# A change to a kernel

A Trainium2 kernel in raw Bass for eight cores. Each change is traced through the code before it is run; then its result is given, and at the end why.

## The inputs

From the reference program:

~~~python
D_MODEL = 1024
BATCH = 1
SEQ = 512
DEPTH = 1
MEM_LEN = 256
MEM_HEADS = 4
MEM_HEAD_DIM = D_MODEL // 8
RET_HEADS = 4
RET_QK_DIM = D_MODEL // 8
RET_V_DIM = D_MODEL // 4
RET_CHUNK = 128
ROPE_BASE = 10000.0
POOL_WINDOWS = (2, 4, 8, 16)
POOL_GROUP = D_MODEL // 8
POOL_WIDTH = POOL_GROUP * len(POOL_WINDOWS)
FFN_HIDDEN = 4 * D_MODEL
N_BRANCHES = 3
EPS = 1e-6
RET_QK_W = RET_HEADS * RET_QK_DIM
RET_V_W = RET_HEADS * RET_V_DIM
MEM_Q_W = MEM_HEADS * MEM_HEAD_DIM
COL_SIZES = (RET_QK_W, RET_QK_W, RET_V_W, RET_V_W, POOL_WIDTH, MEM_Q_W, N_BRANCHES * D_MODEL)
COL_SPLITS = tuple(int(s) for s in np.cumsum(COL_SIZES)[:-1])
IN_PROJ_W = int(sum(COL_SIZES))
kernel_name = "hybrid_retention_pool_memory_encoder"
_drawn_inputs = setup_inputs
def setup_inputs(seed: int = 0) -> dict:
    key = jax.random.key(seed)
    ks = jax.random.split(key, 20)
    f32 = jnp.float32
    def dense(k, shape, fan_in):
        return jax.random.normal(k, shape, f32) * (fan_in ** -0.5)
    base = 1.0 - 2.0 ** (-5.0 - jnp.arange(RET_HEADS, dtype=f32))
    base_logit = jnp.log(base) - jnp.log1p(-base)
    decay_logit = base_logit[None, None, :] + 0.05 * jax.random.normal(ks[3], (DEPTH, 2, RET_HEADS), f32)
    return {
        "x": jax.random.normal(ks[0], (BATCH, SEQ, D_MODEL), f32),
        "mem": jax.random.normal(ks[1], (BATCH, MEM_LEN, D_MODEL), f32),
        "w_in": dense(ks[2], (DEPTH, D_MODEL, IN_PROJ_W), D_MODEL),
        "ret_decay_logit": decay_logit,
        "w_ret_o": dense(ks[4], (DEPTH, RET_V_W, D_MODEL), RET_V_W),
        "w_pool_grp": dense(ks[5], (DEPTH, len(POOL_WINDOWS), POOL_GROUP, POOL_GROUP), POOL_GROUP),
        "pool_scale": 1.0 + 0.1 * jax.random.normal(ks[6], (DEPTH, POOL_WIDTH), f32),
        "w_pool_o": dense(ks[7], (DEPTH, POOL_WIDTH, D_MODEL), POOL_WIDTH),
        "w_mem_kv": dense(ks[8], (DEPTH, D_MODEL, 2 * MEM_Q_W), D_MODEL),
        "w_mem_o": dense(ks[9], (DEPTH, MEM_Q_W, D_MODEL), MEM_Q_W),
        "w_out": dense(ks[10], (DEPTH, D_MODEL, D_MODEL), D_MODEL),
        "w_ff1": dense(ks[11], (DEPTH, D_MODEL, FFN_HIDDEN), D_MODEL),
        "w_ff2": dense(ks[12], (DEPTH, FFN_HIDDEN, D_MODEL), FFN_HIDDEN),
        "norm1_g": 1.0 + 0.05 * jax.random.normal(ks[13], (DEPTH, D_MODEL), f32),
        "norm2_g": 1.0 + 0.05 * jax.random.normal(ks[14], (DEPTH, D_MODEL), f32),
        "mem_norm_g": 1.0 + 0.05 * jax.random.normal(ks[15], (D_MODEL,), f32),
        "final_norm_g": 1.0 + 0.05 * jax.random.normal(ks[16], (D_MODEL,), f32),
    }
def setup_inputs(seed=0):
    import zlib
    import numpy as np
    out = dict(_drawn_inputs(seed))
    spreads = {}
    factors = {'mem_norm_g': 8.0, 'pool_scale': 4.135, 'norm2_g': 3.112}
    for name, (base, spread) in spreads.items():
        noise = np.random.default_rng([zlib.crc32(name.encode()), seed]).standard_normal(out[name].shape)
        drawn = base * np.exp(spread * noise) if base else spread * noise
        out[name] = __import__('jax').numpy.asarray(drawn.astype(out[name].dtype))
    for name, factor in factors.items():
        out[name] = (out[name] * factor).astype(out[name].dtype)
    return out
~~~

## The kernel

This version passes the check below. Parts that the changes do not touch are left out, as marked.

~~~python
from contextlib import ExitStack
import numpy as np
import concourse.bass as bass
from concourse import mybir
FP32 = mybir.dt.float32
FP32R = mybir.dt.float32r
ALU = mybir.AluOpType
ACT = mybir.ActivationFunctionType
AX = mybir.AxisListType
CORES = 8
P = 128
D = 1024
S = 512
TOK = S // CORES
KD = D // P
TT = S // P
M = 256
MT = M // P
HEADS = 4
VD = 256
HALF = D // 2
POOL_WINDOWS = (2, 4, 8, 16)
HALO = max(POOL_WINDOWS) // 2
NEAR = TOK + 2 * HALO
OWN = slice(HALO, HALO + TOK)
HIDDEN = 4 * D
FF_GROUPS = HIDDEN // D
EPS = 1e-6
QK_SCALE = float(P) ** -0.5
BLOCK = 2048
RING = 10
CHUNKS = 3
KB = 1024
SBUF_BASE, SBUF_END = 16512, 229344
STAGES, BLOCKS = {}, 0
# ... lines 36 to 38 left out
    STAGES[_name] = (BLOCKS, _count)
    BLOCKS += _count
BANK_USES = ([f"xt{t}{c}" for t in range(TT) for c in range(2)] + [f"k{i}" for i in range(HEADS)]
             + ["own", "qm", "gate_r", "qmT"] + [f"mt{t}{c}" for t in range(MT) for c in range(2)] + ["gate_p"]
             + [f"mk{i}" for i in range(HEADS)] + ["sT0", "sT1", "pool", "ms", "gate_m", "g"]
             + [f"G{q}" for q in range(4)] + ["eT", "mix", "vx", "vy", "yT"] + [f"am{q}" for q in range(4)]
             + ["o_pool", "retT", "ax", "ay", "o_ret", "attT", "o_mem0", "o_mem1", "mrgT0", "out0", "mrgT1", "out1", "x1T0",
# ... lines 46 to 48 left out
BANK_OF = {name: (n % 8, n // 8) for n, name in enumerate(BANK_USES)}
KEY_STAGES = ("k", "mk")
BY_BLOCKS = {"vx": "v", "vy": "v", "ax": "mv", "ay": "mv", "o_mem1": "o_mem", "out1": "out"}
KEY_BLOCKS = [n for stage in KEY_STAGES for n in range(STAGES[stage][0], sum(STAGES[stage]))]
def used_count(n):
    return n + 1 - sum(b <= n for b in KEY_BLOCKS)
def encoder_kernel(nc, x_rot, x_half, mem, stream, params, ident_d, cos_d, sin_d, dist_d, band_d, pair_d,
                   grp_d, gain_rows_d, sel_d, out):
    ctx = ExitStack()
    with ctx:
        top = [SBUF_BASE]
        def at(name, offset, width, dtype=FP32, parts=P):
            assert offset + 4 * width <= SBUF_END, name
            return nc.alloc_sbuf_tensor_at(name, [parts, width], dtype, offset=offset)
        def sb(name, width, dtype=FP32, parts=P):
            offset = -(-top[0] // 32) * 32
            top[0] = offset + 4 * width
            return at(name, offset, width, dtype, parts)
        def region(kb):
            here = [top[0]]
            top[0] += kb * KB
            end = top[0]
            def placed(name, width, dtype=FP32, parts=P):
                offset, here[0] = here[0], here[0] + 4 * width
                assert here[0] <= end, name
                return at(name, offset, width, dtype, parts)
            def again():
                here[0] = end - kb * KB
            return placed, again
        def sem(name):
            return ctx.enter_context(nc.semaphore(name))
        def tiles(t, width):
            return t[:, :].rearrange("p (k s) -> p k s", s=width)
        def r32(ap):
            return ap.bitcast(FP32)
        ring = [sb(f"ring{s}", BLOCK) for s in range(RING)]
        placed, again = region(16)
        x_nat = tiles(placed("x_nat", TT * D), D)
# ... lines 87 to 90 left out
        placed, again = region(32)
# ... lines 92 to 94 left out
        again()
        hidT = [placed(f"hidT{g}", S) for g in range(FF_GROUPS)]
        retT, mrgT, h2T, attT = placed("retT", S), placed("mrgT", S), placed("h2T", S), placed("attT", 256)
        xh, x1, x2, x2g, y = (placed(n, S) for n in ("xh", "x1", "x2", "x2g", "y"))
        relu = [placed(f"relu{b}", S) for b in range(2)]
        gain_f = placed("gain_f", S)
        placed, again = region(8)
# ... lines 102 to 104 left out
        placed, again = region(8)
        kT = tiles(placed("kT", HEADS * S), S)
        again()
        GT = tiles(placed("GT", KD * 256), 256)
        wk_hi, wk_lo = sb("wk_hi", CHUNKS * S, FP32R), sb("wk_lo", CHUNKS * S, FP32R)
        sT_hi, sT_lo = wk_hi[:, 0:2 * S], wk_lo[:, 0:2 * S]
        aT_hi, aT_lo = wk_hi[:, 2 * S:3 * S], wk_lo[:, 2 * S:3 * S]
        placed, again = region(26)
        cos, sin = placed("cos", S), placed("sin", S)
        dist, far, near = (placed(n, TT * TOK) for n in ("dist", "far", "near"))
        swapped = [placed(f"swapped{b}", S) for b in range(2)]
        k_cos, k_sin = placed("k_cos", S), [placed(f"k_sin{b}", S) for b in range(2)]
        mem_squares = placed("mem_squares", D)[:, :]
        qm_nat = placed("qm_nat", S)
        q_swap, q_cos, q_sin = (placed(n, HEADS * TOK) for n in ("q_swap", "q_cos", "q_sin"))
        again()
        pool_nat, expo, scores = placed("pool_nat", S), placed("expo", S), placed("scores", 2 * S)
        mixT, swish, o_nat, att_nat = placed("mixT", 256), placed("swish", S), placed("o_nat", S), placed("att_nat", 256)
        gain_rows, sel = placed("gain_rows", S, parts=2), placed("sel", P, parts=2)
        mkT = tiles(sb("mkT", HEADS * M), M)
        placed, again = region(4)
# ... lines 126 to 130 left out
        band, yT, grp = sb("band", 4 * TOK), sb("yT", 4 * TOK), sb("grp", 4 * P)
        sig = {b: sb(f"sig_{b}", S) for b in ("r", "p", "m")}
        ident, pair = sb("ident", P), sb("pair", P)
        par = sb("params", 3 * KD + 4 + 2 * HEADS)
        g1, g_mem, g2 = (par[:, KD * j:KD * (j + 1)] for j in range(3))
        pscale, logit = par[:, 3 * KD:3 * KD + 4], par[:, 3 * KD + 4:]
        tiny = sb
        ssq, msq, rms = tiny("ssq", 8), tiny("msq", 8), tiny("rms", 8)
        score_div, score_scale, own_rms = tiny("score_div", TT), tiny("score_scale", TT), tiny("own_rms", 2)
# ... lines 140 to 146 left out
        bank = [ctx.enter_context(nc.psum_tensor(f"bank{b}", [P, S], FP32)) for b in range(8)]
        raw_in = [sem(f"raw_in{s}") for s in range(RING)]
        rows_in = [sem(f"rows_in{s}") for s in range(TT + MT)]
        params_in, ident_in, rope_in, dist_in = sem("params_in"), sem("ident_in"), sem("rope_in"), sem("dist_in")
        late_in, stored = sem("late_in"), sem("stored")
        tail_in, final_in = sem("tail_in"), sem("final_in")
        block_used, keys_done, mem_keys_done = sem("block_used"), sem("keys_done"), sem("mem_keys_done")
# ... lines 154 to 159 left out
        squares_summed, msq_set, rms_set, normed = (sem(n) for n in ("squares_summed", "msq_set", "rms_set", "normed"))
        score_scale_set, own_set, rms_clear = sem("score_scale_set"), sem("own_set"), sem("rms_clear")
# ... lines 162 to 164 left out
        halves_swapped, sin_done, kT_ready = sem("halves_swapped"), sem("sin_done"), sem("kT_ready")
# ... lines 166 to 180 left out
        def psum(name):
            return bank[BANK_OF[name][0]]
        def free_sem(name):
            return bank_free[BANK_OF[name][0]]
        def full(name):
            stage = BY_BLOCKS.get(name, name)
            if stage in STAGES:
                first, count = STAGES[stage]
                return block_used, used_count(first + count - 1)
            if name[0] == "k":
                return keys_done, int(name[1]) + 1
            if name[:2] == "mk":
                return mem_keys_done, int(name[2]) + 1
            b = BANK_OF[name][0]
            counted = [u for u in BANK_USES if BANK_OF[u][0] == b and u not in STAGES and u not in BY_BLOCKS
                       and u[0] != "k" and u[:2] != "mk"]
            return bank_full[b], counted.index(name) + 1
        def by_gain(gain, k0, k1, width):
            return gain[:, k0:k1].unsqueeze(2).broadcast_to([P, k1 - k0, width])
        block = ctx.enter_context(nc.Block())
        @block.sync
        def _(sp):
            def load_blocks(stage):
                first, count = STAGES[stage]
                for n in range(first, first + count):
                    if n >= RING:
                        old = n - RING
                        if old in KEY_BLOCKS:
                            sp.wait_ge(chunks_split, 4 * (KEY_BLOCKS.index(old) + 1))
                        else:
                            sp.wait_ge(block_used, used_count(old))
                    whole = D if n == BLOCKS - 1 else BLOCK
                    sp.dma_start(ring[n % RING][:, 0:whole], stream[n][:, 0:whole]).then_inc(raw_in[n % RING], 16)
                    if whole < BLOCK:
                        sp.dma_start(ring[n % RING][:, whole:], stream[n][:, whole:]).then_inc(tail_in, 16)
            for t in range(TT):
                sp.dma_start(x_nat[:, t, :], x_rot[t * P:(t + 1) * P, :]).then_inc(rows_in[t], 16)
            load_blocks("k")
            sp.dma_start(dist[:, :], dist_d).then_inc(dist_in, 16)
            sp.dma_start(cos[0:P // 2, :], cos_d).then_inc(rope_in, 16)
            sp.dma_start(sin[P // 2:P, :], sin_d).then_inc(rope_in, 16)
            load_blocks("qm")
            for t in range(MT):
                sp.dma_start(mem_nat[:, t, :], mem[t * P:(t + 1) * P, :]).then_inc(rows_in[TT + t], 16)
            for dst, src in ((band[0:NEAR, :], band_d), (grp[:, :], grp_d), (pair[:, :], pair_d)):
                sp.dma_start(dst, src).then_inc(late_in, 16)
            for stage in list(STAGES)[2:]:
                if stage == "out":
                    sp.wait_ge(GT_ready, 4)
                    for dst, src in ((xh[:, :], x_half), (gain_rows[:, :], gain_rows_d), (sel[:, :], sel_d)):
                        sp.dma_start(dst, src).then_inc(final_in, 16)
                load_blocks(stage)
            for c in range(2):
                cols = slice(c * HALF // 2, (c + 1) * HALF // 2)
                sp.wait_ge(y_ready[c], 1)
                sp.dma_start(out[:, cols], y[:, cols]).then_inc(stored, 16)
            sp.wait_ge(stored, 32)
        LATE, FINAL = 3 * 16, 3 * 16
        def chunk_free(q):
            if q % KD == KD - 1:
                return keys_done, HEADS
            return chunk_used, q + 1 - q // KD
        @block.tensor
        def _(pe):
            def open_bank(name):
                b, uses = BANK_OF[name]
                if uses:
                    pe.wait_ge(bank_free[b], uses)
            def block_in(n):
                pe.wait_ge(raw_in[n % RING], 16 * (n // RING + 1))
                return ring[n % RING]
            def project(stage, lhs, blocks=None):
                first, count = STAGES[stage]
                dst = psum(stage)
                for b in range(count) if blocks is None else blocks:
                    if b == 0:
                        open_bank(stage)
                    w = block_in(first + b)
                    for kk in range(2):
                        k = 2 * b + kk
                        if first + b == BLOCKS - 1 and kk:
                            pe.wait_ge(tail_in, 16)
                        for half in range(2):
                            c = kk * D + half * HALF
                            last = pe.matmul(dst[half * TOK:(half + 1) * TOK, :], lhs(k), w[:, c:c + HALF],
                                             start=k == 0, stop=k == 2 * count - 1)
                    last.then_inc(block_used, 1)
# ... lines 268 to 284 left out
            def transpose_halves(name, src, first, tiles):
                open_bank(name)
                for c in range(tiles):
                    cols = slice((first + c) * P, (first + c + 1) * P)
                    last = pe.transpose(psum(name)[:, c * P:(c + 1) * P], src[:, cols], ident[:, :])
                last.then_inc(full(name)[0], 1)
            def halves_of(tile):
                return lambda j: tile[:, j * TOK:(j + 1) * TOK]
            def own(k):
                return hN[:, k, OWN]
            def three(dst, wh, wl, xh, xl, first, last):
                pe.matmul(dst, wh, xh, start=first, stop=False)
                pe.matmul(dst, wh, xl, start=False, stop=False)
                return pe.matmul(dst, wl, xh, start=False, stop=last)
            def keys(stage, x_hi, x_lo, width, done):
                for i in range(HEADS):
                    open_bank(f"{stage}{i}")
                for k in range(KD):
                    q = KEY_STAGES.index(stage) * KD + k
                    pe.wait_ge(chunks_split, q + 1)
                    for i in range(HEADS):
                        c = (q % CHUNKS) * S + i * P
                        last = three(psum(f"{stage}{i}")[:, 0:width], wk_hi[:, c:c + P], wk_lo[:, c:c + P],
                                     x_hi[:, k, :], x_lo[:, k, :], k == 0, k == KD - 1)
                        if k == KD - 1:
                            last.then_inc(done, 1)
                    if k < KD - 1:
                        last.then_inc(chunk_used, 1)
            def values(stage, uses, lhs, width):
# ... lines 314 to 317 left out
                for b in range(count):
# ... lines 319 to 326 left out
                    last.then_inc(block_used, 1)
            def turn_rows(kind, t, rows, rows_sem, count):
                pe.wait_ge(rows_sem, count)
                for c in range(2):
                    name = f"{kind}{t}{c}"
                    open_bank(name)
                    for j in range(4):
                        f = (4 * c + j) * P
                        last = pe.transpose(psum(name)[:, j * P:(j + 1) * P], rows[:, t, f:f + P], ident[:, :])
                    last.then_inc(full(name)[0], 1)
            pe.wait_ge(ident_in, 16)
            for t in range(TT):
                turn_rows("xt", t, x_nat, rows_in[t], 16)
            pe.wait_ge(hT_ready, 2 * TT)
            keys("k", hT_hi, hT_lo, S, keys_done)
            pe.wait_ge(rms_set, 1)
            open_bank("own")
            for half in range(2):
                last = pe.matmul(psum("own")[half * TOK:(half + 1) * TOK, 0:2], ident[:, OWN], rms[:, 0:2],
                                 start=True, stop=True)
            last.then_inc(full("own")[0], 1)
            pe.wait_ge(near_ready, 1)
            project("qm", own)
            project("gate_r", own)
# ... lines 351 to 354 left out
            project("gate_p", own)
            pe.wait_ge(memT_ready, 2 * MT)
            keys("mk", memT_hi, memT_lo, M, mem_keys_done)
            pe.wait_ge(kT_ready, HEADS)
# ... lines 359 to 437 left out
            def am_head(k, head):
                c = (head % 2) * P + (head // 2) * TOK
                return amT[:, k, c:c + TOK]
# ... lines 441 to 447 left out
            def att_head(head):
                return attT[:, (head % 2) * P + (head // 2) * TOK:(head % 2) * P + (head // 2 + 1) * TOK]
            for part in range(2):
                project_part("o_mem", att_head, part)
            def turn_merged(part):
                pe.wait_ge(merged, part + 1)
                transpose_halves(f"mrgT{part}", sig["r"], 2 * part, 2)
# ... lines 455 to 462 left out
            for part in range(2):
                pe.wait_ge(x1_ready, part + 1)
                transpose_halves(f"x1T{part}", x1, 2 * part, 2)
            for c in range(2):
                pe.wait_ge(h2T_ready, c + 1)
                project("ff1_0", halves_of(h2T), (2 * c, 2 * c + 1))
            pe.wait_ge(x1_squared, 1)
            open_bank("norm2")
            pe.matmul(psum("norm2")[:, 0:2], pair[:, :], ssq2[:, :], start=True, stop=True)\
                .then_inc(full("norm2")[0], 1)
            def turn_hidden(g):
                pe.wait_ge(relu_set, g + 1)
                transpose_halves(f"hidT{g}", relu[g % 2], 0, 4)
            project("ff1_1", halves_of(h2T), (0, 1))
            turn_hidden(0)
            project("ff1_1", halves_of(h2T), (2, 3))
            pe.wait_ge(final_in, FINAL)
            open_bank("gain_f")
            pe.matmul(psum("gain_f")[:, :], sel[:, :], gain_rows[:, :], start=True, stop=True)\
# ... lines 482 to 488 left out
            def hidden(k):
                return halves_of(hidT[k // KD])(k % KD)
# ... lines 491 to 500 left out
            last.then_inc(full("norm_f")[0], 1)
        @block.scalar
        def _(act):
            act.dma_start(ident[:, :], ident_d).then_inc(ident_in, 16)
            act.dma_start(par[:, :], params).then_inc(params_in, 16)
            act.wait_ge(consts_set, 1)
            act.activation(warm[:, :], minus_half[:, :], ACT.Square)
            def square_rows(s, rows):
                act.wait_ge(rows_in[s], 16)
                if s:
                    act.wait_ge(squares_summed, s)
                act.activation(junk[:, :], rows, ACT.Square, accum_out=ssq[:, s:s + 1]).then_inc(squares_summed, 1)
            def sigmoid(dst, name):
                act.wait_ge(*full(name))
                act.activation(dst[:, :], psum(name)[:, :], ACT.Sigmoid, scale=own_rms[:, 0:1]).then_inc(sig_set, 1)
            def round_turned(name, dst):
                act.wait_ge(*full(name))
                act.activation(dst, psum(name)[:, :].rearrange("p (k n) -> p k n", n=P), ACT.Copy)\
                    .then_inc(turned_rounded, 1)
            def round_x(t):
                for c in range(2):
                    round_turned(f"xt{t}{c}", hT_hi[:, 4 * c:4 * c + 4, t * P:(t + 1) * P])
            def round_chunk(q, gain):
                n, k = KEY_BLOCKS[q // 4], q % KD
                act.wait_ge(raw_in[n % RING], 16 * (n // RING + 1))
                if q >= CHUNKS:
                    act.wait_ge(*chunk_free(q - CHUNKS))
                act.activation(wk_hi[:, (q % CHUNKS) * S:(q % CHUNKS + 1) * S],
                               ring[n % RING][:, (q % 4) * S:(q % 4 + 1) * S], ACT.Copy, scale=gain[:, k:k + 1])\
                    .then_inc(chunk_rounded, 1)
            def round_rows(dst, src):
                act.activation(dst, src, ACT.Copy).then_inc(rows_rounded, 1)
# ... lines 533 to 551 left out
            for i in range(HEADS):
# ... lines 553 to 556 left out
                act.activation(dst[0:half, :], src[half:P, :], ACT.Copy)
                act.activation(dst[half:P, :], src[0:half, :], ACT.Copy).then_inc(halves_swapped, 1)
            act.wait_ge(keys_done, HEADS)
            act.wait_ge(near_ready, 1)
            for t in range(TT):
                round_rows(row_hi[:, t, :], x_nat[:, t, :])
            act.wait_ge(*full("qm"))
            act.wait_ge(own_set, 1)
            act.activation(qm_nat[:, :], psum("qm")[:, :], ACT.Copy, scale=own_rms[:, 0:1]).then_inc(qm_copied, 1)
            act.wait_ge(qm_copied, 1)
            act.sem_inc(free_sem("qm"), 1)
            sigmoid(sig["r"], "gate_r")
            act.wait_ge(*full("qmT"))
            turned = psum("qmT")[:, :].rearrange("p (h c n) -> p h c n", c=2, n=TOK)
            swap = q_swap[:, :].rearrange("p (h n) -> p h n", n=TOK)
# ... lines 572 to 618 left out
            def square_hidden(g):
                act.wait_ge(*full(f"hidT{g}"))
                act.activation(hidT[g][:, :], psum(f"hidT{g}")[:, :], ACT.Square).then_inc(hidT_ready, 1)
# ... lines 622 to 637 left out
        def _(dve):
            steps = [0]
            def link(ins):
                ins.then_inc(vec_step, 1)
                steps[0] += 1
                dve.wait_ge(vec_step, steps[0])
            def mean_square(s):
                dve.tensor_scalar(msq[:, s:s + 1], ssq[:, s:s + 1], 1.0 / D, EPS, ALU.mult, ALU.add)\
                    .then_inc(msq_set, 1)
            def norm_rows(s, rows):
                dve.wait_ge(rms_set, s - TT + 2)
                dve.tensor_scalar(rows, rows, rms[:, s:s + 1], None, ALU.mult).then_inc(normed, 1)
            def gained(name, dst, gain, k0, k1, width):
                dve.wait_ge(*full(name))
                return dve.tensor_tensor(dst, psum(name)[:, 0:(k1 - k0) * width]
                                         .rearrange("p (k n) -> p k n", n=width),
                                         by_gain(gain, k0, k1, width), ALU.mult)
            def rest_of_turned(name, count, dst, hi):
                dve.wait_ge(turned_rounded, count)
                return dve.tensor_tensor(dst, psum(name)[:, :].rearrange("p (k n) -> p k n", n=P), r32(hi),
                                         ALU.subtract)
            def rest_of_x(t):
                for c in range(2):
                    name = f"xt{t}{c}"
                    tile = (slice(None), slice(4 * c, 4 * c + 4), slice(t * P, (t + 1) * P))
                    rest_of_turned(name, 2 * t + c + 1, hT_lo[tile], hT_hi[tile]).then_inc(free_sem(name), 1)
            def rest_of_chunk(q, gain):
                n, k, c = KEY_BLOCKS[q // 4], q % KD, slice((q % CHUNKS) * S, (q % CHUNKS + 1) * S)
                dve.wait_ge(chunk_rounded, q + 1)
                dve.scalar_tensor_tensor(out=wk_lo[:, c], in0=ring[n % RING][:, (q % 4) * S:(q % 4 + 1) * S],
                                         scalar=gain[:, k:k + 1], in1=r32(wk_hi[:, c]), op0=ALU.mult,
                                         op1=ALU.subtract).then_inc(chunks_split, 1)
            def rest_of_rows(s, dst, src, hi):
                dve.wait_ge(rows_rounded, s + 1)
                dve.tensor_tensor(dst, src, r32(hi), ALU.subtract).then_inc(rows_split, 1)
# ... lines 673 to 705 left out
                                          op0=ALU.mult, op1=ALU.add))
            for q in range(CHUNKS, 6):
                rest_of_chunk(q, g1)
            dve.wait_ge(dist_in, 16)
            dve.wait_ge(squares_summed, TT)
            link(dve.tensor_scalar(score_div[:, :], ssq[:, 0:TT], 1.0 / (D * QK_SCALE), EPS / QK_SCALE,
                                   ALU.mult, ALU.add))
# ... lines 713 to 732 left out
            for i in range(HEADS):
                name = f"k{i}"
                dve.wait_ge(halves_swapped, i + 1)
                if i:
                    dve.wait_ge(kT_ready, i)
                dve.tensor_tensor(k_cos[:, :], psum(name)[:, :], cos[:, :], ALU.mult).then_inc(free_sem(name), 1)
                dve.wait_ge(free_sem(name), BANK_OF[name][1] + 1)
                dve.wait_ge(sin_done, i + 1)
                dve.tensor_tensor(kT[:, i, :], k_cos[:, :], k_sin[i % 2][:, :], ALU.add).then_inc(kT_ready, 1)
            dve.wait_ge(*full("own"))
            dve.tensor_scalar(own_rms[:, :], psum("own")[:, 0:2], 1.0, None, ALU.mult).then_inc(own_set, 1)
            dve.wait_ge(own_set, 1)
            dve.sem_inc(free_sem("own"), 1)
            for t in range(TT):
                rest_of_rows(t, row_lo[:, t, :], x_nat[:, t, :], row_hi[:, t, :])
            dve.wait_ge(sig_set, 1)
            dve.sem_inc(free_sem("gate_r"), 1)
# ... lines 750 to 752 left out
            dve.tensor_tensor(q_cos_h, turned[:, :, 0, :], cos[:, OWN].unsqueeze(1).broadcast_to([P, HEADS, TOK]),
                              ALU.mult).then_inc(free_sem("qmT"), 1)
            dve.wait_ge(free_sem("qmT"), BANK_OF["qmT"][1] + 1)
            dve.wait_ge(q_sin_done, 1)
# ... lines 757 to 786 left out
            dve.sem_inc(free_sem("gate_p"), 1)
# ... lines 788 to 801 left out
            def pair_of_tiles(name, dst, q, gain, ready):
                gained(name, dst[:, 2 * q:2 * q + 2, :], gain, 2 * q, 2 * q + 2, 256).then_inc(ready, 1)
                dve.wait_ge(ready, q + 1)
                dve.sem_inc(free_sem(name), 1)
# ... lines 806 to 864 left out
            for n, c in enumerate(parts):
# ... lines 866 to 868 left out
                    .then_inc(free_sem(name), 1)
                dve.wait_ge(free_sem(name), BANK_OF[name][1] + 1)
                dve.tensor_tensor(sig["r"][:, c], sig["m"][:, c], sig["p"][:, c], ALU.add).then_inc(merged, 1)
            dve.wait_ge(final_in, FINAL)
            for n, c in enumerate(parts):
                dve.wait_ge(*full(f"out{n}"))
                dve.tensor_tensor(x1[:, c], psum(f"out{n}")[:, 0:HALF // 2], xh[:, c], ALU.add).then_inc(x1_ready, 1)
            for c in range(2):
                gained(f"x1T{c}", tiles(h2T, TOK)[:, 4 * c:4 * c + 4, :], g2, 4 * c, 4 * c + 4, TOK)\
# ... lines 878 to 882 left out
            def relu_group(g):
                name = f"ff1_{g}"
                dve.wait_ge(*full(name))
                if g >= 2:
                    dve.wait_ge(*full(f"hidT{g - 2}"))
                dve.tensor_scalar(relu[g % 2][:, :], psum(name)[:, :], 0.0, None, ALU.max).then_inc(relu_set, 1)
                dve.wait_ge(relu_set, g + 1)
                dve.sem_inc(free_sem(name), 1)
# ... lines 891 to 908 left out
            dve.wait_ge(x2_ready, 2)
            dve.tensor_tensor(x2g[:, parts[1]], x2[:, parts[1]], gain_f[:, parts[1]], ALU.mult).then_inc(x2g_set, 1)
            dve.wait_ge(*full("norm_f"))
            dve.tensor_scalar(ms_f[:, :], psum("norm_f")[:, 0:2], 1.0 / D, EPS, ALU.mult, ALU.add).then_inc(ms_f_set, 1)
            dve.wait_ge(rms_f_set, 1)
            dve.wait_ge(x2_squared, 2)
            dve.scalar_tensor_tensor(out=y[:, parts[0]], in0=x2[:, parts[0]], scalar=rms_f[:, 0:1],
                                     in1=gain_f[:, parts[0]], op0=ALU.mult, op1=ALU.mult).then_inc(y_ready[0], 1)
        @block.gpsimd
        def _(pool):
            pool.memset(minus_half[:, :], -0.5).then_inc(consts_set, 1)
            pool.wait_ge(consts_set, 1)
            def inv_sqrt(dst, src, width):
                return pool.tensor_tensor(dst, src, minus_half[:, 0:width], ALU.pow)
            pool.wait_ge(rms_clear, 1)
            for n, s in enumerate((0, TT, TT + 1)):
                pool.wait_ge(msq_set, n + 1)
                inv_sqrt(rms[:, s:s + 1], msq[:, s:s + 1], 1).then_inc(rms_set, 1)
            pool.wait_ge(rope_set, 2)
            for i in range(HEADS):
                pool.wait_ge(halves_swapped, i + 1)
                if i >= 2:
                    pool.wait_ge(kT_ready, i - 1)
                pool.tensor_tensor(k_sin[i % 2][:, :], swapped[i % 2][:, :], sin[:, :], ALU.mult).then_inc(sin_done, 1)
            pool.wait_ge(q_swapped, 1)
            pool.tensor_tensor(q_sin[:, :].rearrange("p (h n) -> p h n", n=TOK),
                               q_swap[:, :].rearrange("p (h n) -> p h n", n=TOK),
                               sin[:, OWN].unsqueeze(1).broadcast_to([P, HEADS, TOK]), ALU.mult)\
                .then_inc(q_sin_done, 1)
            pool.wait_ge(var_set, 1)
            inv_sqrt(ret_rstd[:, :], ret_var[:, :], 2).then_inc(rstd_set, 1)
            pool.wait_ge(ms_f_set, 1)
            inv_sqrt(rms_f[:, :], ms_f[:, :], 2).then_inc(rms_f_set, 1)
def rotated_rows(core):
    return (np.arange(S) + core * TOK - HALO) % S
def shape_tables(core):
    f32 = np.float32
    pos = rotated_rows(core)
    own = core * TOK + np.arange(TOK)
    inv = (f32(10000.0) ** (-np.arange(0, P, 2, dtype=f32) / f32(P))).astype(f32)
    angle = (pos.astype(f32)[None, :] * inv[:, None]).astype(f32)
    cos, sin = np.cos(angle).astype(f32), np.sin(angle).astype(f32)
    distance = (own[None, :] - pos[:, None]).reshape(TT, P, TOK).transpose(1, 0, 2).reshape(P, TT * TOK)
    band = np.zeros((NEAR, len(POOL_WINDOWS), TOK), f32)
    for g, w in enumerate(POOL_WINDOWS):
        for n in range(TOK):
            lo, hi = max(own[n] - w // 2, 0), min(own[n] + w // 2, S)
            rows = np.arange(lo, hi) - core * TOK + HALO
            band[rows, g, n] += f32(1.0) / f32(hi - lo)
            band[n + HALO, g, n] -= f32(1.0)
    part = np.arange(P)
    return {
        "identity": np.eye(P, dtype=f32),
        "cos_table": cos,
        "sin_table": sin,
        "distance": distance.astype(f32),
        "band": band.reshape(NEAR, -1),
        "pair": (part[:, None] % TOK == part[None, :] % TOK).astype(f32),
        "select": (part[None, :] // TOK == np.arange(2)[:, None]).astype(f32),
    }
def blocks_of(w):
    k, cols = w.shape[0] // P, w.shape[1]
    per = BLOCK // cols
    return w.reshape(k // per, per, P, cols).transpose(0, 2, 1, 3).reshape(k // per, P, BLOCK)
def by_halves(w):
    return w.reshape(-1, 2, KD // 2, P, w.shape[1]).transpose(0, 2, 1, 3, 4).reshape(w.shape)
def weight_stream(w_in, w_ret_o, w_pool_o, w_mem_kv, w_mem_o, w_out, w_ff1, w_ff2):
    w = w_in[0]
    q, k, v, g = w[:, 0:512], w[:, 512:1024], w[:, 1024:2048], w[:, 2048:3072]
    pool, mq, gates = w[:, 3072:3584], w[:, 3584:4096], w[:, 4096:]
    parts = {"k": k, "qm": np.concatenate([q, mq], axis=1), "gate_r": gates[:, 0:D], "gate_p": gates[:, D:2 * D],
             "gate_m": gates[:, 2 * D:], "mk": w_mem_kv[0][:, 0:512], "mv": w_mem_kv[0][:, 512:], "pool": pool,
             "g": g, "v": v, "o_pool": w_pool_o[0], "o_mem": w_mem_o[0], "o_ret": by_halves(w_ret_o[0]),
             "out": by_halves(w_out[0]), "ff2": by_halves(w_ff2[0])}
    for j in range(FF_GROUPS):
        parts[f"ff1_{j}"] = by_halves(w_ff1[0][:, j * D:(j + 1) * D])
    return np.ascontiguousarray(np.concatenate([blocks_of(parts[s]) for s in STAGES]))
def kernel(x, mem, w_in, ret_decay_logit, w_ret_o, w_pool_grp, pool_scale, w_pool_o, w_mem_kv, w_mem_o, w_out,
           w_ff1, w_ff2, norm1_g, norm2_g, mem_norm_g, final_norm_g):
    from concourse.bass_utils import run_bass_kernel_spmd
    def by_tile(gain):
        return gain.reshape(-1, P).T
    g2 = norm2_g[0].reshape(2, KD // 2, P).transpose(2, 1, 0).reshape(P, KD)
    params = np.ascontiguousarray(np.concatenate(
        [by_tile(norm1_g[0]), by_tile(mem_norm_g), g2, by_tile(pool_scale[0]),
         np.broadcast_to(ret_decay_logit[0].reshape(1, 2 * HEADS), (P, 2 * HEADS))], axis=1))
    shared = {
        "mem": np.ascontiguousarray(mem[0]),
        "stream": weight_stream(w_in, w_ret_o, w_pool_o, w_mem_kv, w_mem_o, w_out, w_ff1, w_ff2),
        "params": params,
        "grp": np.ascontiguousarray(w_pool_grp[0].transpose(1, 0, 2).reshape(P, 4 * P)),
        "gain_rows": np.ascontiguousarray(final_norm_g.reshape(2, HALF)),
    }
    in_maps = []
    for core in range(CORES):
        own = x[0, core * TOK:(core + 1) * TOK]
        in_maps.append({
            "x_rot": np.ascontiguousarray(x[0][rotated_rows(core)]),
            "x_half": np.ascontiguousarray(own.reshape(TOK, 2, HALF).transpose(1, 0, 2).reshape(P, HALF)),
            **shared, **shape_tables(core)})
    nc = bass.Bass("TRN2", target_bir_lowering=False)
    ap = {name: nc.dram_tensor(f"in_{name}", a.shape, FP32, kind="ExternalInput").ap()
          for name, a in in_maps[0].items()}
    out = nc.dram_tensor("out", (P, HALF), FP32, kind="ExternalOutput").ap()
    encoder_kernel(nc, ap["x_rot"], ap["x_half"], ap["mem"], ap["stream"], ap["params"], ap["identity"],
                   ap["cos_table"], ap["sin_table"], ap["distance"], ap["band"], ap["pair"], ap["grp"],
                   ap["gain_rows"], ap["select"], out)
    result = run_bass_kernel_spmd(nc, [{f"in_{n}": a for n, a in m.items()} for m in in_maps],
                                  core_ids=list(range(CORES)))
    rows = [result.results[c]["out"].reshape(2, TOK, HALF).transpose(1, 0, 2).reshape(TOK, D) for c in range(CORES)]
    return np.concatenate(rows)[None]
~~~

## The check

Each version is built for the chip and then run in the instruction-level simulator with its race detector on. The run must end, and the outputs must be finite and agree with the reference within bounds. A version can fail by a data race, a semaphore race, a deadlock, NaN or inf, wrong values, a read of memory that it has not written, or a refusal by the build. The simulator fills memory that was never written with NaN and refuses most reads of bytes that still belong to an earlier tile.

## Change 1, to the kernel above

~~~diff
--- before.py
+++ after.py
@@ -22,7 +22,7 @@
 POOL_WINDOWS = (2, 4, 8, 16)
 HALO = max(POOL_WINDOWS) // 2
 NEAR = TOK + 2 * HALO
-OWN = slice(HALO, HALO + TOK)
+OWN = slice(0, TOK)
 HIDDEN = 4 * D
 FF_GROUPS = HIDDEN // D
 EPS = 1e-6
@@ -39,7 +39,7 @@
     STAGES[_name] = (BLOCKS, _count)
     BLOCKS += _count
 BANK_USES = ([f"xt{t}{c}" for t in range(TT) for c in range(2)] + [f"k{i}" for i in range(HEADS)]
-             + ["own", "qm", "gate_r", "qmT"] + [f"mt{t}{c}" for t in range(MT) for c in range(2)] + ["gate_p"]
+             + ["qm", "gate_r", "qmT"] + [f"mt{t}{c}" for t in range(MT) for c in range(2)] + ["gate_p"]
              + [f"mk{i}" for i in range(HEADS)] + ["sT0", "sT1", "pool", "ms", "gate_m", "g"]
              + [f"G{q}" for q in range(4)] + ["eT", "mix", "vx", "vy", "yT"] + [f"am{q}" for q in range(4)]
              + ["o_pool", "retT", "ax", "ay", "o_ret", "attT", "o_mem0", "o_mem1", "mrgT0", "out0", "mrgT1", "out1", "x1T0",
@@ -52,7 +52,7 @@
 KEY_BLOCKS = [n for stage in KEY_STAGES for n in range(STAGES[stage][0], sum(STAGES[stage]))]
 def used_count(n):
     return n + 1 - sum(b <= n for b in KEY_BLOCKS)
-def encoder_kernel(nc, x_rot, x_half, mem, stream, params, ident_d, cos_d, sin_d, dist_d, band_d, pair_d,
+def encoder_kernel(nc, x_rot, mem, stream, params, cos_d, sin_d, band_d,
                    grp_d, gain_rows_d, sel_d, out):
     ctx = ExitStack()
     with ctx:
@@ -95,7 +95,7 @@
         again()
         hidT = [placed(f"hidT{g}", S) for g in range(FF_GROUPS)]
         retT, mrgT, h2T, attT = placed("retT", S), placed("mrgT", S), placed("h2T", S), placed("attT", 256)
-        xh, x1, x2, x2g, y = (placed(n, S) for n in ("xh", "x1", "x2", "x2g", "y"))
+        x1, x2, x2g, y = (placed(n, S) for n in ("x1", "x2", "x2g", "y"))
         relu = [placed(f"relu{b}", S) for b in range(2)]
         gain_f = placed("gain_f", S)
         placed, again = region(8)
@@ -109,13 +109,13 @@
         wk_hi, wk_lo = sb("wk_hi", CHUNKS * S, FP32R), sb("wk_lo", CHUNKS * S, FP32R)
         sT_hi, sT_lo = wk_hi[:, 0:2 * S], wk_lo[:, 0:2 * S]
         aT_hi, aT_lo = wk_hi[:, 2 * S:3 * S], wk_lo[:, 2 * S:3 * S]
-        placed, again = region(26)
+        placed, again = region(24)
         cos, sin = placed("cos", S), placed("sin", S)
         dist, far, near = (placed(n, TT * TOK) for n in ("dist", "far", "near"))
         swapped = [placed(f"swapped{b}", S) for b in range(2)]
-        k_cos, k_sin = placed("k_cos", S), [placed(f"k_sin{b}", S) for b in range(2)]
+        k_sin = [placed(f"k_sin{b}", S) for b in range(2)]
         mem_squares = placed("mem_squares", D)[:, :]
-        qm_nat = placed("qm_nat", S)
+        steps_off = qm_nat = placed("qm_nat", S)
         q_swap, q_cos, q_sin = (placed(n, HEADS * TOK) for n in ("q_swap", "q_cos", "q_sin"))
         again()
         pool_nat, expo, scores = placed("pool_nat", S), placed("expo", S), placed("scores", 2 * S)
@@ -131,9 +131,11 @@
         band, yT, grp = sb("band", 4 * TOK), sb("yT", 4 * TOK), sb("grp", 4 * P)
         sig = {b: sb(f"sig_{b}", S) for b in ("r", "p", "m")}
         ident, pair = sb("ident", P), sb("pair", P)
-        par = sb("params", 3 * KD + 4 + 2 * HEADS)
+        xh = sb("xh", S)
+        par = sb("params", 3 * KD + 4 + 2 * HEADS + TT)
         g1, g_mem, g2 = (par[:, KD * j:KD * (j + 1)] for j in range(3))
-        pscale, logit = par[:, 3 * KD:3 * KD + 4], par[:, 3 * KD + 4:]
+        pscale, logit = par[:, 3 * KD:3 * KD + 4], par[:, 3 * KD + 4:3 * KD + 4 + 2 * HEADS]
+        places = par[:, 3 * KD + 4 + 2 * HEADS:]
         tiny = sb
         ssq, msq, rms = tiny("ssq", 8), tiny("msq", 8), tiny("rms", 8)
         score_div, score_scale, own_rms = tiny("score_div", TT), tiny("score_scale", TT), tiny("own_rms", 2)
@@ -147,7 +149,9 @@
         bank = [ctx.enter_context(nc.psum_tensor(f"bank{b}", [P, S], FP32)) for b in range(8)]
         raw_in = [sem(f"raw_in{s}") for s in range(RING)]
         rows_in = [sem(f"rows_in{s}") for s in range(TT + MT)]
-        params_in, ident_in, rope_in, dist_in = sem("params_in"), sem("ident_in"), sem("rope_in"), sem("dist_in")
+        params_in, rope_in = sem("params_in"), sem("rope_in")
+        steps_set, ident_set, pair_set, xh_set = sem("steps_set"), sem("ident_set"), sem("pair_set"), sem("xh_set")
+        distance_set = sem("distance_set")
         late_in, stored = sem("late_in"), sem("stored")
         tail_in, final_in = sem("tail_in"), sem("final_in")
         block_used, keys_done, mem_keys_done = sem("block_used"), sem("keys_done"), sem("mem_keys_done")
@@ -216,18 +220,17 @@
             for t in range(TT):
                 sp.dma_start(x_nat[:, t, :], x_rot[t * P:(t + 1) * P, :]).then_inc(rows_in[t], 16)
             load_blocks("k")
-            sp.dma_start(dist[:, :], dist_d).then_inc(dist_in, 16)
             sp.dma_start(cos[0:P // 2, :], cos_d).then_inc(rope_in, 16)
             sp.dma_start(sin[P // 2:P, :], sin_d).then_inc(rope_in, 16)
             load_blocks("qm")
             for t in range(MT):
                 sp.dma_start(mem_nat[:, t, :], mem[t * P:(t + 1) * P, :]).then_inc(rows_in[TT + t], 16)
-            for dst, src in ((band[0:NEAR, :], band_d), (grp[:, :], grp_d), (pair[:, :], pair_d)):
+            for dst, src in ((band[0:NEAR, :], band_d), (grp[:, :], grp_d)):
                 sp.dma_start(dst, src).then_inc(late_in, 16)
             for stage in list(STAGES)[2:]:
                 if stage == "out":
                     sp.wait_ge(GT_ready, 4)
-                    for dst, src in ((xh[:, :], x_half), (gain_rows[:, :], gain_rows_d), (sel[:, :], sel_d)):
+                    for dst, src in ((gain_rows[:, :], gain_rows_d), (sel[:, :], sel_d)):
                         sp.dma_start(dst, src).then_inc(final_in, 16)
                 load_blocks(stage)
             for c in range(2):
@@ -235,7 +238,7 @@
                 sp.wait_ge(y_ready[c], 1)
                 sp.dma_start(out[:, cols], y[:, cols]).then_inc(stored, 16)
             sp.wait_ge(stored, 32)
-        LATE, FINAL = 3 * 16, 3 * 16
+        LATE, FINAL = 2 * 16, 2 * 16
         def chunk_free(q):
             if q % KD == KD - 1:
                 return keys_done, HEADS
@@ -334,17 +337,11 @@
                         f = (4 * c + j) * P
                         last = pe.transpose(psum(name)[:, j * P:(j + 1) * P], rows[:, t, f:f + P], ident[:, :])
                     last.then_inc(full(name)[0], 1)
-            pe.wait_ge(ident_in, 16)
+            pe.wait_ge(ident_set, 1)
             for t in range(TT):
                 turn_rows("xt", t, x_nat, rows_in[t], 16)
             pe.wait_ge(hT_ready, 2 * TT)
             keys("k", hT_hi, hT_lo, S, keys_done)
-            pe.wait_ge(rms_set, 1)
-            open_bank("own")
-            for half in range(2):
-                last = pe.matmul(psum("own")[half * TOK:(half + 1) * TOK, 0:2], ident[:, OWN], rms[:, 0:2],
-                                 start=True, stop=True)
-            last.then_inc(full("own")[0], 1)
             pe.wait_ge(near_ready, 1)
             project("qm", own)
             project("gate_r", own)
@@ -467,6 +464,7 @@
                 pe.wait_ge(h2T_ready, c + 1)
                 project("ff1_0", halves_of(h2T), (2 * c, 2 * c + 1))
             pe.wait_ge(x1_squared, 1)
+            pe.wait_ge(pair_set, 1)
             open_bank("norm2")
             pe.matmul(psum("norm2")[:, 0:2], pair[:, :], ssq2[:, :], start=True, stop=True)\
                 .then_inc(full("norm2")[0], 1)
@@ -501,7 +499,6 @@
             last.then_inc(full("norm_f")[0], 1)
         @block.scalar
         def _(act):
-            act.dma_start(ident[:, :], ident_d).then_inc(ident_in, 16)
             act.dma_start(par[:, :], params).then_inc(params_in, 16)
             act.wait_ge(consts_set, 1)
             act.activation(warm[:, :], minus_half[:, :], ACT.Square)
@@ -561,7 +558,7 @@
             for t in range(TT):
                 round_rows(row_hi[:, t, :], x_nat[:, t, :])
             act.wait_ge(*full("qm"))
-            act.wait_ge(own_set, 1)
+            act.wait_ge(own_set, 2)
             act.activation(qm_nat[:, :], psum("qm")[:, :], ACT.Copy, scale=own_rms[:, 0:1]).then_inc(qm_copied, 1)
             act.wait_ge(qm_copied, 1)
             act.sem_inc(free_sem("qm"), 1)
@@ -706,7 +703,11 @@
                                           op0=ALU.mult, op1=ALU.add))
             for q in range(CHUNKS, 6):
                 rest_of_chunk(q, g1)
-            dve.wait_ge(dist_in, 16)
+            dve.wait_ge(steps_set, 1)
+            for t in range(TT):
+                ins = dve.tensor_scalar(dist[:, t * TOK:(t + 1) * TOK], steps_off[:, 0:TOK], places[:, t:t + 1], None,
+                                        ALU.subtract)
+            link(ins)
             dve.wait_ge(squares_summed, TT)
             link(dve.tensor_scalar(score_div[:, :], ssq[:, 0:TT], 1.0 / (D * QK_SCALE), EPS / QK_SCALE,
                                    ALU.mult, ALU.add))
@@ -735,14 +736,11 @@
                 dve.wait_ge(halves_swapped, i + 1)
                 if i:
                     dve.wait_ge(kT_ready, i)
-                dve.tensor_tensor(k_cos[:, :], psum(name)[:, :], cos[:, :], ALU.mult).then_inc(free_sem(name), 1)
+                dve.tensor_tensor(kT[:, i, :], psum(name)[:, :], cos[:, :], ALU.mult).then_inc(free_sem(name), 1)
                 dve.wait_ge(free_sem(name), BANK_OF[name][1] + 1)
                 dve.wait_ge(sin_done, i + 1)
-                dve.tensor_tensor(kT[:, i, :], k_cos[:, :], k_sin[i % 2][:, :], ALU.add).then_inc(kT_ready, 1)
-            dve.wait_ge(*full("own"))
-            dve.tensor_scalar(own_rms[:, :], psum("own")[:, 0:2], 1.0, None, ALU.mult).then_inc(own_set, 1)
-            dve.wait_ge(own_set, 1)
-            dve.sem_inc(free_sem("own"), 1)
+                dve.tensor_tensor(kT[:, i, :], kT[:, i, :], k_sin[i % 2][:, :], ALU.add).then_inc(kT_ready, 1)
+            dve.wait_ge(own_set, 2)
             for t in range(TT):
                 rest_of_rows(t, row_lo[:, t, :], x_nat[:, t, :], row_hi[:, t, :])
             dve.wait_ge(sig_set, 1)
@@ -869,7 +867,7 @@
                     .then_inc(free_sem(name), 1)
                 dve.wait_ge(free_sem(name), BANK_OF[name][1] + 1)
                 dve.tensor_tensor(sig["r"][:, c], sig["m"][:, c], sig["p"][:, c], ALU.add).then_inc(merged, 1)
-            dve.wait_ge(final_in, FINAL)
+            dve.wait_ge(xh_set, 2)
             for n, c in enumerate(parts):
                 dve.wait_ge(*full(f"out{n}"))
                 dve.tensor_tensor(x1[:, c], psum(f"out{n}")[:, 0:HALF // 2], xh[:, c], ALU.add).then_inc(x1_ready, 1)
@@ -916,7 +914,21 @@
                                      in1=gain_f[:, parts[0]], op0=ALU.mult, op1=ALU.mult).then_inc(y_ready[0], 1)
         @block.gpsimd
         def _(pool):
+            pool.iota(steps_off[:, 0:P], [[1, P]], base=0, channel_multiplier=-1, allow_small_or_imprecise_dtypes=True)\
+                .then_inc(steps_set, 1)
             pool.memset(minus_half[:, :], -0.5).then_inc(consts_set, 1)
+            pool.wait_ge(steps_set, 1)
+            pool.tensor_scalar(ident[:, :], steps_off[:, 0:P], 0.0, None, ALU.is_equal).then_inc(ident_set, 1)
+            pool.wait_ge(ident_set, 1)
+            for half in range(2):
+                ins = pool.tensor_tensor(pair[:, half * TOK:(half + 1) * TOK], ident[:, 0:TOK], ident[:, TOK:P], ALU.add)
+            ins.then_inc(pair_set, 1)
+            pool.wait_ge(pair_set, 1)
+            pool.wait_ge(rows_in[0], 16)
+            for half in range(2):
+                pool.tensor_copy(xh[half * TOK:(half + 1) * TOK, :], x_nat[OWN, 0, half * HALF:(half + 1) * HALF])\
+                    .then_inc(xh_set, 1)
+                pool.wait_ge(xh_set, half + 1)
             pool.wait_ge(consts_set, 1)
             def inv_sqrt(dst, src, width):
                 return pool.tensor_tensor(dst, src, minus_half[:, 0:width], ALU.pow)
@@ -924,6 +936,11 @@
             for n, s in enumerate((0, TT, TT + 1)):
                 pool.wait_ge(msq_set, n + 1)
                 inv_sqrt(rms[:, s:s + 1], msq[:, s:s + 1], 1).then_inc(rms_set, 1)
+                if n == 0:
+                    pool.wait_ge(rms_set, 1)
+                    for half in range(2):
+                        pool.tensor_copy(own_rms[half * TOK:(half + 1) * TOK, :], rms[OWN, 0:2]).then_inc(own_set, 1)
+                        pool.wait_ge(own_set, half + 1)
             pool.wait_ge(rope_set, 2)
             for i in range(HEADS):
                 pool.wait_ge(halves_swapped, i + 1)
@@ -940,7 +957,8 @@
             pool.wait_ge(ms_f_set, 1)
             inv_sqrt(rms_f[:, :], ms_f[:, :], 2).then_inc(rms_f_set, 1)
 def rotated_rows(core):
-    return (np.arange(S) + core * TOK - HALO) % S
+    away = np.concatenate([np.arange(TOK + HALO), np.arange(-HALO, 0), np.arange(TOK + HALO, S - HALO)])
+    return (away + core * TOK) % S
 def shape_tables(core):
     f32 = np.float32
     pos = rotated_rows(core)
@@ -948,22 +966,18 @@
     inv = (f32(10000.0) ** (-np.arange(0, P, 2, dtype=f32) / f32(P))).astype(f32)
     angle = (pos.astype(f32)[None, :] * inv[:, None]).astype(f32)
     cos, sin = np.cos(angle).astype(f32), np.sin(angle).astype(f32)
-    distance = (own[None, :] - pos[:, None]).reshape(TT, P, TOK).transpose(1, 0, 2).reshape(P, TT * TOK)
     band = np.zeros((NEAR, len(POOL_WINDOWS), TOK), f32)
     for g, w in enumerate(POOL_WINDOWS):
         for n in range(TOK):
             lo, hi = max(own[n] - w // 2, 0), min(own[n] + w // 2, S)
-            rows = np.arange(lo, hi) - core * TOK + HALO
+            rows = (np.arange(lo, hi) - core * TOK) % NEAR
             band[rows, g, n] += f32(1.0) / f32(hi - lo)
-            band[n + HALO, g, n] -= f32(1.0)
+            band[n, g, n] -= f32(1.0)
     part = np.arange(P)
     return {
-        "identity": np.eye(P, dtype=f32),
         "cos_table": cos,
         "sin_table": sin,
-        "distance": distance.astype(f32),
         "band": band.reshape(NEAR, -1),
-        "pair": (part[:, None] % TOK == part[None, :] % TOK).astype(f32),
         "select": (part[None, :] // TOK == np.arange(2)[:, None]).astype(f32),
     }
 def blocks_of(w):
@@ -989,29 +1003,28 @@
     def by_tile(gain):
         return gain.reshape(-1, P).T
     g2 = norm2_g[0].reshape(2, KD // 2, P).transpose(2, 1, 0).reshape(P, KD)
-    params = np.ascontiguousarray(np.concatenate(
+    params = np.concatenate(
         [by_tile(norm1_g[0]), by_tile(mem_norm_g), g2, by_tile(pool_scale[0]),
-         np.broadcast_to(ret_decay_logit[0].reshape(1, 2 * HEADS), (P, 2 * HEADS))], axis=1))
+         np.broadcast_to(ret_decay_logit[0].reshape(1, 2 * HEADS), (P, 2 * HEADS))], axis=1)
     shared = {
         "mem": np.ascontiguousarray(mem[0]),
         "stream": weight_stream(w_in, w_ret_o, w_pool_o, w_mem_kv, w_mem_o, w_out, w_ff1, w_ff2),
-        "params": params,
         "grp": np.ascontiguousarray(w_pool_grp[0].transpose(1, 0, 2).reshape(P, 4 * P)),
         "gain_rows": np.ascontiguousarray(final_norm_g.reshape(2, HALF)),
     }
     in_maps = []
     for core in range(CORES):
-        own = x[0, core * TOK:(core + 1) * TOK]
+        places = (rotated_rows(core) - core * TOK).reshape(TT, P).T - np.arange(P)[:, None]
         in_maps.append({
             "x_rot": np.ascontiguousarray(x[0][rotated_rows(core)]),
-            "x_half": np.ascontiguousarray(own.reshape(TOK, 2, HALF).transpose(1, 0, 2).reshape(P, HALF)),
+            "params": np.ascontiguousarray(np.concatenate([params, places.astype(params.dtype)], axis=1)),
             **shared, **shape_tables(core)})
     nc = bass.Bass("TRN2", target_bir_lowering=False)
     ap = {name: nc.dram_tensor(f"in_{name}", a.shape, FP32, kind="ExternalInput").ap()
           for name, a in in_maps[0].items()}
     out = nc.dram_tensor("out", (P, HALF), FP32, kind="ExternalOutput").ap()
-    encoder_kernel(nc, ap["x_rot"], ap["x_half"], ap["mem"], ap["stream"], ap["params"], ap["identity"],
-                   ap["cos_table"], ap["sin_table"], ap["distance"], ap["band"], ap["pair"], ap["grp"],
+    encoder_kernel(nc, ap["x_rot"], ap["mem"], ap["stream"], ap["params"],
+                   ap["cos_table"], ap["sin_table"], ap["band"], ap["grp"],
                    ap["gain_rows"], ap["select"], out)
     result = run_bass_kernel_spmd(nc, [{f"in_{n}": a for n, a in m.items()} for m in in_maps],
                                   core_ids=list(range(CORES)))
~~~

### Trace

1. Hunks in order.
 - `OWN` becomes columns 0..63. "own" leaves `BANK_USES`, so later uses shift by one bank.
 - The signature loses `x_half`, `ident_d`, `dist_d`, `pair_d`.
 - `xh` leaves the 32 KiB region and becomes its own buffer. The region of 26 becomes 24, without `k_cos`. `steps_off` aliases `qm_nat`. `par` gains TT columns, `places`.
 - New semaphores: `steps_set`, `ident_set`, `pair_set`, `xh_set`, `distance_set`. `ident_in` and `dist_in` go.
 - SP drops four loads, ACT one; `LATE` and `FINAL` become 32.
 - PE drops the "own" matmuls and waits on `ident_set` and `pair_set`. ACT waits `own_set` 2.
 - DVE makes `dist`, uses `kT` in place of `k_cos`, and waits on `own_set` 2 and `xh_set` 2.
 - Pool builds `steps_off`, `ident`, `pair`, `xh`, `own_rms`.
 - Host: row order, band rows, `places`, per-core params.

2. Row order. `away` has 72 + 8 + (504 − 72) = 512 entries: offsets 0..71, then −8..−1, then 72..503. Thus tile 0, partitions 0..63, holds the core's own rows, and the first 80 rows are the near rows. Does the band follow? Rows are `(np.arange(lo, hi) - core * TOK) % NEAR`: offset −8 gives 72, −1 gives 79, 70 stays 70. Entry 72 of `away` is −8, so they agree, and the subtracted 1.0 sits at row n. Core 0 clips at lo = 0 and core 7 at hi = 512, so wrapped rows get no weight. The rope tables use the same `pos`; x, keys and values share one permutation.

3. Distance. `iota` with pattern [[1, P]] and multiplier −1 gives j − p. `places[p, t]` is pos − 64·core − p. The subtraction gives n − p − pos + 64·core + p = own[n] − pos, the old table's value. First case, t=0, p=0, n=0: 0. Core 0, p=72, n=0: pos 504, places 432, result −72 − 432 = −504, as before. All are small integers, exact in FP32. Is `places` loaded when DVE reads it? The earlier printed `rest_of_chunk` calls wait on `chunk_rounded`, and `round_chunk` reads `gain` from the same `par`. ACT's own wait for `params_in` is in left-out lines, but the old code needed it for the same DMA, so the new columns arrive with the old ones.

4. Four `dist` writes, one `link`. Only the t=3 write signals `vec_step`. The Trainium skill states that the VectorE queue is strict FIFO, so the signal of the last write follows the first three. The printed ACT pair writing `dst[0:half]` and `dst[half:P]` signals the same way. `far` and `near` come after the link.

5. `steps_off` shares bytes with `qm_nat`. Could ACT overwrite before DVE reads? ACT's write follows `keys_done` HEADS; those need `chunks_split` 8. DVE's printed loop before `dist` ends at q=5, so q=6 and 7 come after the link, since `rest_of_chunk` runs in the order of q. Pool's `is_equal` read is finished before `pool.wait_ge(ident_set, 1)`, and PE waits on `ident_set` before anything. Both readers precede the write.

6. Layout of the 24 KiB region: cos, sin 4; dist, far, near 3 (7); swapped 4 (11); k_sin 4 (15); mem_squares 4 (19); qm_nat 2 (21); three q buffers 3 (24). The assert allows equality. The second layout ends at 16.5. New overlaps: `o_nat` on k_sin0, `att_nat` on k_sin1, `gain_rows` 14–16 on k_sin1 and mem_squares, `sel` on mem_squares. The DMA pair waits for `GT_ready` 4, long after the memory norms and `kT`. `o_nat` is a result of scores that need `kT_ready` HEADS. No live byte is hit.

7. Space. Region −2048, `xh` +2048. `par` grows from 144 to 160 bytes, and 144 was already rounded to 160 for the next buffer. Growth is zero. In the 32 KiB region `x1` and followers move down 2 KiB; they are written after the out stage, when PE, in program order, has finished keys and the G matmuls, whose operands lay there.

8. Banks. A use's predecessor is eight places back, so only uses within eight of "own" change. Now qm is index 12 (bank 4, after xt20), gate_r 13 (xt21), qmT 14 (xt30), mt00 15 (xt31), mt01 16 (k0), mt10 (k1), mt11 (k2), gate_p 19 (bank 3, k3). mk0 at 20 still follows qm. Does gate_p stall for ever? It waits for the free of k3, which DVE signals in the kT loop before its `own_set` wait; formerly gate_p waited for "own", freed later still. Every changed predecessor is freed no later than the old one. `full` and `free_sem` recompute the counts by name.

9. `kT` in place. For k0, bank 0: the first product signals free to 2, DVE waits for 2, then `sin_done` 1, then adds. k3, bank 3: the same, with value 2. The read-after-write is fenced by the semaphore. PE reads after `kT_ready` 4, signalled by the add.

10. `own_rms`. Pool waits `rms_set` 1 after its own `inv_sqrt`, before the copies read what it wrote. Column 1 comes from the clear behind `rms_clear`; the old matmul read it too. Half 0 raises `own_set` to 1, half 1 to 2; ACT and DVE wait for 2. Pool needs nothing from either after n=0 to get there, so no cycle: the msq wait of n=1 comes later.

11. `pair`: (p==n)+(p==n+64) equals p mod 64 == n, in both halves. The single signal is on the second add; by the skill each Q7 core starts the next instruction after its own share of the last, so completion of the second on all cores implies the first. PE waits `pair_set` before norm2; the later norm_f matmul is behind it.

12. `xh`. Pool reads `x_nat[OWN, 0, ...]` after `rows_in[0]`. Is it overwritten first? Lines placing other buffers over `x_nat` are left out, but DVE's `rest_of_rows` reads all of `x_nat` after `own_set` 2, which Pool signals after both `xh_set` waits, so any overwriter is later. `norm_rows` indices (`s - TT + 2`) fit only memory rows, so the raw residual is copied. Halves land at partitions 0–63 and 64–127 from 0–63: starts 0 and 64, SBUF on both sides. The skill does not spell out a partition rule for a Pool copy that shifts partitions; ACT's printed swap shifts by 64 in the same manner. DVE waits `xh_set` 2 before x1.

13. Counts: late has two DMAs, 32; final two, 32; PE still waits for FINAL. `distance_set` is unused and harmless. Call and signature match in order: x_rot, mem, stream, params, cos, sin, band, grp, gain_rows, select, out. Left-out lines of the kernel might name a removed semaphore; nothing printed shows that.

14. Weighing: no fault followed from the steps. The riskiest new access is the `steps_off` alias, closed by the `keys_done` wait in ACT behind chunks 6 and 7; next is the shifted Pool copy, with legal starts. The forecast is that the version will pass.

Verdict before the run: it passes the check (chance of passing: 88 in 100).

### Result

The version passed the check. It also gave the right result on a Trainium2 chip.

## Why change 1 passed

A near version failed with a data race:

~~~text
RaceCondition: Serialization hazard (Pool instruction with Q7 core 4 writing SBUF partitions 64-79 then Pool instruction with Q7 core 0 writing SBUF partitions 64-79): the earlier instruction is Pool instruction #9 and engine Pool is only synchronized with Pool instructions through #7 when the current instruction issues; two Q7 cores both reading, or both writing, the same 16 SBUF partitions at the same time can corrupt data and hang the Pool engine (seen on trn2 hardware). Make the Pool engine wait for the earlier instruction's completion before it issues the current one.
Earlier instruction:
[cut]
~~~

From that version to this one (the hunks that bear on the fault; 3 others are left out):

~~~diff
--- before.py
+++ after.py
@@ -924,8 +924,10 @@
                 ins = pool.tensor_tensor(pair[:, half * TOK:(half + 1) * TOK], ident[:, 0:TOK], ident[:, TOK:P], ALU.add)
             ins.then_inc(pair_set, 1)
+            pool.wait_ge(pair_set, 1)
             pool.wait_ge(rows_in[0], 16)
             for half in range(2):
-                ins = pool.tensor_copy(xh[half * TOK:(half + 1) * TOK, :], x_nat[OWN, 0, half * HALF:(half + 1) * HALF])
-            ins.then_inc(xh_set, 1)
+                pool.tensor_copy(xh[half * TOK:(half + 1) * TOK, :], x_nat[OWN, 0, half * HALF:(half + 1) * HALF])\
+                    .then_inc(xh_set, 1)
+                pool.wait_ge(xh_set, half + 1)
             pool.wait_ge(consts_set, 1)
             def inv_sqrt(dst, src, width):
@@ -938,6 +940,6 @@
                     pool.wait_ge(rms_set, 1)
                     for half in range(2):
-                        ins = pool.tensor_copy(own_rms[half * TOK:(half + 1) * TOK, :], rms[OWN, 0:2])
-                    ins.then_inc(own_set, 1)
+                        pool.tensor_copy(own_rms[half * TOK:(half + 1) * TOK, :], rms[OWN, 0:2]).then_inc(own_set, 1)
+                        pool.wait_ge(own_set, half + 1)
             pool.wait_ge(rope_set, 2)
             for i in range(HEADS):
~~~

The riskiest new lines are the Pool copies into `xh[half * TOK:(half + 1) * TOK, :]`. The settled rule is that Q7 cores count from an operand's start partition. At half 1 the write starts at partition 64, so core 0 writes 64-79. In the `pair` adds, which span 128 partitions, core 4 writes 64-79.

The message states the rule that decides it: two Q7 cores writing the same 16 partitions at once can corrupt data and hang Pool. The buffers may differ. The near version had no `pool.wait_ge(pair_set, 1)` before the copies. Its message names core 4, then core 0, on 64-79, with Pool synchronized only through #7 when #9 is the earlier instruction. The later one is the half 1 copy into `xh`: the only other Pool write that starts at partition 64, the half 1 copy into `own_rms`, stands behind the `rms_set` wait. The earlier one is then a `pair` add, by the numbers likely the second. `rows_in[0]` counts a DMA and waits for no Pool instruction.

Here `pool.wait_ge(pair_set, 1)` makes the adds finish first. `pool.wait_ge(xh_set, half + 1)` ends the half 1 copy before `inv_sqrt`, where core 4 would write 64-79 again. The `own_rms` copies have the same shape: `pool.wait_ge(rms_set, 1)` guards them before, `pool.wait_ge(own_set, half + 1)` after. That those later pairs would be reported without their waits is not run.

The trace in hindsight. The forecast was right, but the deciding risk was not closed by its reason. Step 12 passes the shifted copy with "starts 0 and 64" and ACT's swap; the point was which Q7 core writes 64-79, and the fences are `pair_set`, `xh_set` and `own_set`. Step 14 repeats this with "legal starts". Step 11 uses the per-core order only for `pair`'s completion.

False: step 1, "SP drops four loads". SP drops three (`dist_d`, `pair_d`, `x_half`); ACT drops the fourth, `ident_d`.

Steps 3, 6, 7 and 12 lean in part on left-out lines: the `params_in` wait, late users of the 24 KiB region, the 32 KiB layout, overlays of `x_nat`. The pass settles those doubts for this run, and the chip run gave the right result.

To carry over. When a Pool instruction whose operand starts at a nonzero partition is added beside Pool instructions over other start partitions, recount which Q7 core serves each 16 partitions, and look for a Pool wait on the earlier instruction's completion on both sides, even where the buffers differ.
